# Retiming of the norm turns, final-norm square roots, gate exponentials and gate normalisation in the slot-scheduled layer kernel

A Trainium2 kernel in raw Bass, reviewed for correctness before it was run.

## The reference

~~~python
import jax, jax.numpy as jnp
from jax import lax
import numpy as np
D_MODEL = 1024
BATCH = 1
SEQ = 1024
DEPTH = 1
DEC_BATCH = 1
DEC_SEQ = 32
PAST_LEN = 1024
CHUNK = 64
D_MIX = D_MODEL
D_RET = D_MIX // 2
H_RET = 4
DK_RET = D_RET // H_RET
DV_RET = DK_RET
D_CONV = D_MIX - D_RET
CONV_W = 3
D_IN = 4 * D_RET + 3 * D_CONV
ROPE_THETA = 10000.0
RMS_EPS = 1e-6
PEER_HEADS = 8
N_KEYS = 128
N_EXPERTS = N_KEYS * N_KEYS
PEER_TOPK = 16
D_KEY = 256
D_KEY_HALF = D_KEY // 2
PEER_BLOCK = 256
kernel_name = "hybrid_retention_shortconv_peer_stream_step"
def rms_scale(x):
    xf = x.astype(jnp.float32)
    return xf * lax.rsqrt(jnp.mean(xf * xf, axis=-1, keepdims=True) + RMS_EPS)
def rmsnorm(x, g):
    return (rms_scale(x) * g.astype(jnp.float32)).astype(x.dtype)
def retention_log_decay():
    return np.log1p(-np.exp2(-5.0 - np.arange(H_RET))).astype(np.float32)
def rotary(x, pos):
    half = x.shape[-1] // 2
    inv = ROPE_THETA ** (-jnp.arange(half, dtype=jnp.float32) / half)
    ang = pos.astype(jnp.float32)[:, None] * inv[None, :]
    cos = jnp.cos(ang).astype(x.dtype)
    sin = jnp.sin(ang).astype(x.dtype)
    x1, x2 = x[..., :half], x[..., half:]
    return jnp.concatenate([x1 * cos - x2 * sin, x1 * sin + x2 * cos], axis=-1)
def retention_block(state, q, k, v):
    L = q.shape[2]
    lg = jnp.asarray(retention_log_decay())
    idx = jnp.arange(L, dtype=jnp.float32)
    dist = jnp.abs(idx[:, None] - idx[None, :])
    intra_decay = jnp.exp(lg[:, None, None] * dist).astype(q.dtype)
    q_decay = jnp.exp(lg[:, None] * (idx + 1.0)).astype(q.dtype)
    k_decay = jnp.exp(lg[:, None] * (L - 1.0 - idx)).astype(q.dtype)
    chunk_decay = jnp.exp(lg * L).astype(q.dtype)
    scores = jnp.einsum('bhid,bhjd->bhij', q, k) * intra_decay
    o = (jnp.einsum('bhij,bhje->bhie', scores, v)
         + jnp.einsum('bhid,bhde->bhie', q * q_decay[..., None], state))
    new_state = (chunk_decay[:, None, None] * state
                 + jnp.einsum('bhjd,bhje->bhde', k * k_decay[..., None], v))
    return o, new_state
def retention(state, q, k, v):
    B, H, L, _ = q.shape
    if L <= CHUNK:
        return retention_block(state, q, k, v)
    n = L // CHUNK
    def to_chunks(t):
        return jnp.moveaxis(t.reshape(B, H, n, CHUNK, t.shape[-1]), 2, 0)
    def step(s, qkv):
        o, s_new = retention_block(s, qkv[0], qkv[1], qkv[2])
        return s_new, o
    s_fin, o = lax.scan(step, state, (to_chunks(q), to_chunks(k), to_chunks(v)))
    o = jnp.moveaxis(o, 0, 2).reshape(B, H, L, v.shape[-1])
    return o, s_fin
def short_conv(buf, u, w):
    L = u.shape[1]
    ext = jnp.concatenate([buf.astype(u.dtype), u], axis=1)
    y = w[0] * ext[:, 0:L]
    for j in range(1, CONV_W):
        y = y + w[j] * ext[:, j:j + L]
    return y, ext[:, L:]
def peer(x, wq, keys1, keys2, u_tab, v_tab):
    shp = x.shape
    xt = x.reshape(-1, shp[-1])
    T = xt.shape[0]
    n_blk = -(-T // PEER_BLOCK)
    pad = n_blk * PEER_BLOCK - T
    xt = jnp.pad(xt, ((0, pad), (0, 0))).reshape(n_blk, PEER_BLOCK, shp[-1])
    def block(xb):
        q = (xb @ wq).reshape(PEER_BLOCK, PEER_HEADS, 2, D_KEY_HALF)
        s1 = jnp.einsum('thd,hnd->thn', q[:, :, 0], keys1)
        s2 = jnp.einsum('thd,hnd->thn', q[:, :, 1], keys2)
        v1, i1 = lax.top_k(s1, PEER_TOPK)
        v2, i2 = lax.top_k(s2, PEER_TOPK)
        cand = (v1[..., :, None] + v2[..., None, :]).reshape(PEER_BLOCK, PEER_HEADS, PEER_TOPK * PEER_TOPK)
        cidx = (i1[..., :, None] * N_KEYS + i2[..., None, :]).reshape(PEER_BLOCK, PEER_HEADS, PEER_TOPK * PEER_TOPK)
        top_s, sel = lax.top_k(cand, PEER_TOPK)
        eidx = jnp.take_along_axis(cidx, sel, axis=-1)
        gate = jax.nn.softmax(top_s.astype(jnp.float32), axis=-1).astype(xb.dtype)
        act = jax.nn.gelu(jnp.einsum('td,thkd->thk', xb, u_tab[eidx]))
        return jnp.einsum('thk,thkd->td', gate * act, v_tab[eidx])
    out = lax.map(block, xt)
    return out.reshape(-1, shp[-1])[:T].reshape(shp)
def layer(x, ret_state, conv_buf, pos0, g_mix, w_in, conv_w, w_out, g_ffn, wq, keys1, keys2, u_tab, v_tab):
    B, L, _ = x.shape
    h = rmsnorm(x, g_mix)
    proj = h @ w_in
    q, k, v, g, gb, gc, hc = jnp.split(
        proj, [D_RET, 2 * D_RET, 3 * D_RET, 4 * D_RET, 4 * D_RET + D_CONV, 4 * D_RET + 2 * D_CONV], axis=-1)
    def heads(t):
        return t.reshape(B, L, H_RET, -1).transpose(0, 2, 1, 3)
    pos = pos0 + jnp.arange(L, dtype=jnp.int32)
    q = rotary(heads(q), pos) * (DK_RET ** -0.5)
    k = rotary(heads(k), pos)
    o, ret_new = retention(ret_state, q, k, heads(v))
    o = rms_scale(o).astype(x.dtype)
    o = o.transpose(0, 2, 1, 3).reshape(B, L, D_RET) * jax.nn.silu(g)
    conv_y, conv_new = short_conv(conv_buf, gc * hc, conv_w)
    c = gb * conv_y
    x = x + jnp.concatenate([o, c], axis=-1) @ w_out
    x = x + peer(rmsnorm(x, g_ffn), wq, keys1, keys2, u_tab, v_tab)
    return x, ret_new, conv_new
def setup_inputs(seed: int = 0) -> dict:
    key = jax.random.key(seed)
    ks = jax.random.split(key, 16)
    nrm = jax.random.normal
    f32 = jnp.float32
    return {
        "x_prompt": nrm(ks[0], (BATCH, SEQ, D_MODEL), f32),
        "x_sample": nrm(ks[1], (DEC_BATCH, DEC_SEQ, D_MODEL), f32),
        "state_ret": nrm(ks[2], (DEPTH, DEC_BATCH, H_RET, DK_RET, DV_RET), f32),
        "state_conv": nrm(ks[3], (DEPTH, DEC_BATCH, CONV_W - 1, D_CONV), f32),
        "norm_mix_g": 1.0 + 0.02 * nrm(ks[4], (DEPTH, D_MODEL), f32),
        "w_in": nrm(ks[5], (DEPTH, D_MODEL, D_IN), f32) * D_MODEL ** -0.5,
        "conv_w": nrm(ks[6], (DEPTH, CONV_W, D_CONV), f32) * CONV_W ** -0.5,
        "w_out": nrm(ks[7], (DEPTH, D_MIX, D_MODEL), f32) * D_MIX ** -0.5,
        "norm_ffn_g": 1.0 + 0.02 * nrm(ks[8], (DEPTH, D_MODEL), f32),
        "peer_wq": nrm(ks[9], (DEPTH, D_MODEL, PEER_HEADS * D_KEY), f32) * D_MODEL ** -0.5,
        "peer_keys1": nrm(ks[10], (DEPTH, PEER_HEADS, N_KEYS, D_KEY_HALF), f32) * D_KEY_HALF ** -0.5,
        "peer_keys2": nrm(ks[11], (DEPTH, PEER_HEADS, N_KEYS, D_KEY_HALF), f32) * D_KEY_HALF ** -0.5,
        "peer_u": nrm(ks[12], (DEPTH, N_EXPERTS, D_MODEL), f32) * D_MODEL ** -0.5,
        "peer_v": nrm(ks[13], (DEPTH, N_EXPERTS, D_MODEL), f32) * PEER_HEADS ** -0.5,
        "norm_final_g": 1.0 + 0.02 * nrm(ks[14], (D_MODEL,), f32),
    }
def reference(x_prompt, x_sample, state_ret, state_conv, norm_mix_g, w_in, conv_w, w_out,
              norm_ffn_g, peer_wq, peer_keys1, peer_keys2, peer_u, peer_v, norm_final_g):
    yp, ys = x_prompt, x_sample
    bp = x_prompt.shape[0]
    rp_list, cp_list, rs_list, cs_list = [], [], [], []
    for l in range(DEPTH):
        w = (norm_mix_g[l], w_in[l], conv_w[l], w_out[l], norm_ffn_g[l],
             peer_wq[l], peer_keys1[l], peer_keys2[l], peer_u[l], peer_v[l])
        r0 = jnp.zeros((bp, H_RET, DK_RET, DV_RET), x_prompt.dtype)
        c0 = jnp.zeros((bp, CONV_W - 1, D_CONV), x_prompt.dtype)
        yp, rp, cp = layer(yp, r0, c0, 0, *w)
        ys, rs, cs = layer(ys, state_ret[l].astype(x_sample.dtype), state_conv[l], PAST_LEN, *w)
        rp_list.append(rp)
        cp_list.append(cp)
        rs_list.append(rs)
        cs_list.append(cs)
    y_prompt = rmsnorm(yp, norm_final_g)
    y_sample = rmsnorm(ys, norm_final_g)
    new_state_ret_prompt = jnp.stack(rp_list)
    new_state_conv_prompt = jnp.stack(cp_list)
    new_state_ret_sample = jnp.stack(rs_list)
    new_state_conv_sample = jnp.stack(cs_list)
    return (y_prompt, y_sample, new_state_ret_prompt, new_state_conv_prompt, new_state_ret_sample, new_state_conv_sample)
_drawn_inputs = setup_inputs
def setup_inputs(seed=0):
    import zlib
    import numpy as np
    out = dict(_drawn_inputs(seed))
    spreads = {}
    factors = {'norm_ffn_g': 2.89, 'norm_final_g': 2.874}
    for name, (base, spread) in spreads.items():
        noise = np.random.default_rng([zlib.crc32(name.encode()), seed]).standard_normal(out[name].shape)
        drawn = base * np.exp(spread * noise) if base else spread * noise
        out[name] = __import__('jax').numpy.asarray(drawn.astype(out[name].dtype))
    for name, factor in factors.items():
        out[name] = (out[name] * factor).astype(out[name].dtype)
    return out
~~~

## The kernel before

This version passed the check below.

Parts that the change does not touch are left out, as marked.

~~~python
from contextlib import ExitStack
import concourse.bass as bass
from concourse import mybir
F32 = mybir.dt.float32
I32 = mybir.dt.int32
U32 = mybir.dt.uint32
ALU = mybir.AluOpType
ACT = mybir.ActivationFunctionType
AX_X = mybir.AxisListType.X
P = 128
D = 1024
KC = D // P
SEQ = 1024
DEC = 32
TOK = SEQ + DEC
TILES = SEQ // P
SAMPLE = TILES
H = 4
RET = H * P
CH = (D - RET) // P
PH = 8
BLK = 2 * PH
NK = 128
TOPK = 16
STEPS = PH * TOPK
QUADS = P // DEC
TOTAL = TILES * STEPS + STEPS // QUADS
RING = 7
BUFFERS = 3
UNIT = 256
RET_UNITS = 4 * RET // UNIT
CONV_UNITS = 3 * CH
EPS = 1e-6
LOWEST = -3.0e38
GROUPS = [(0, 1), (2, 3, 4), (5, 6, 7, SAMPLE)]
FIRST = -2 * STEPS
LAST = TOTAL + 16
FIRST_USE = [FIRST + 24, 48, 365]
RET_EVERY = [4, 3, 3]
CONV_EVERY = [4, 4, 4]
MIX_AT = [FIRST + 60, 130, 460]
MIX_EVERY = 21
PASS_EVERY = 16
SECOND_RET = [-139, -118, -114, -110, -106, 0, 1, 3]
SECOND_CONV = [14, 20, 6, 9]
SECOND_CONV_EVERY = [1, 1, 1, 1]
LATER = (4, 6, 7, SAMPLE)
LATER_AT = {4: (374, 11), 6: (654, 16), 7: (775, 10), SAMPLE: (856, 9)}
KEPT = RET // P
FIRST_ROOT = -121
CONSTS_AT = -165
QUADS_AT = 7 * STEPS + 64
QUADS_IN = 0
SPLIT = 2
def rows_of(t):
    return P if t < SAMPLE else DEC
def group_of(t):
    return [j for j, tiles in enumerate(GROUPS) if t in tiles][0]
def width(j):
    return sum(rows_of(t) for t in GROUPS[j])
def column(t):
    return P * (t - GROUPS[group_of(t)][0])
def place(t):
    return GROUPS[group_of(t)].index(t)
def first_use_at(j):
    return FIRST_USE[j]
def conv_at(j):
    return first_use_at(j) + RET_EVERY[j] * RET_UNITS * (1 if j == 0 else len(GROUPS[j])) + 5 * (j == 1)
def mix_at(t):
    return 5 if t == 1 else MIX_AT[group_of(t)] + MIX_EVERY * place(t)
def out_at(t):
    j = group_of(t)
    after = mix_at(SAMPLE) + 22 + 10 * place(t) if j == 2 else mix_at(t) + 22
    return max(after, conv_at(j) + CONV_EVERY[j] * CONV_UNITS + 2 + 10 * place(t))
def x_turn_at(t):
    if t < 2:
        return first_use_at(0) - 4 + 16 * t
    return {2: 40, 3: 45, 4: 48}.get(t, first_use_at(2) - 7 + 4 * place(t))
def x_root_at(t):
    return x_turn_at(t) - 3 if t < 2 else x1_root_at(1) if group_of(t) == 1 else x_turn_at(GROUPS[2][0]) - 3
def x1_root_at(t):
    return {1: out_at(1) + 11, 2: mix_at(4) + 16, 3: out_at(4) + 10, 5: out_at(6) + 10, 7: out_at(SAMPLE) + 10}.get(t, out_at(t) + 10)
def end_of(t):
    return min((t + 1) * STEPS, TOTAL)
def sum_root_at(t):
    return {0: mix_at(2) + 16}.get(t, end_of(t) + 3)
def residual_stays(t):
    return t < 4
def sums_before_x1(t):
    return t - 2
def outs_before_back(t):
    return sum(out_at(u) <= end_of(t) for u in range(TILES + 1))
def sums_before_out(t):
    return sum(end_of(u) < out_at(t) for u in range(TILES + 1))
TURNS = [(x_turn_at(t), t, "x") for t in range(TILES + 1)]
TURNS += [(33, 0, "xn"), (out_at(1) + 15, 1, "xn")]
for j in range(1, len(GROUPS)):
    TURNS += [(out_at(GROUPS[j][-1]) + 12 + 3 * place(t), t, "xn") for t in GROUPS[j]]
TURNS.sort()
def x_turn(t):
    return [x[1:] for x in TURNS].index((t, "x"))
def last_turn_at(j):
    return max(x[0] for x in TURNS if group_of(x[1]) == j and x[2] == "xn")
PASSES = [(0, 0, (0,), -130, 4, 0), (0, 1, (0,), 2, 16, 0), (0, 2, (0,), 13, 3, 1), (0, 3, (0,), 20, 3, 1)]
PASSES += [(0, h, (0, 1), 45 + 14 * (h - 4), 3, 0) for h in range(4, PH)]
PASSES += [(0, h, (1,), 97 + 8 * h, 3, 0) for h in range(4)]
for j in range(1, len(GROUPS)):
    PASSES += [(j, h, GROUPS[j], last_turn_at(j) + 5 + PASS_EVERY * h, 2, 0) for h in range(PH)]
ON_CHIP = {n: p[1] for n, p in enumerate(PASSES) if p[2] == (0,) or p[2] == (1,) and p[1] in (2, 3)}
SCORED = {(2, 3, 4): [(2, 0), (4, 2), (3, 7)], (5, 6, 7, SAMPLE): [(5, 0), (7, 2), (SAMPLE, 4), (6, 7)],
          (0, 1): [(0, 0), (1, 7)], (0,): [(0, 0)], (1,): [(1, 0)]}
SCORES = [(h, t) for _, h, tiles, *_ in PASSES for t, _ in SCORED[tiles]]
def head_of(m):
    j, h = PASSES[m][:2]
    return {0: 2, 2: 0}.get(h, h) if j == 1 else h
def queried_for(h, t):
    return 2 * (pass_of(h, t) + 1)
# ... lines 118 to 121 left out
SECOND_FIRST = [n for n, p in enumerate(PASSES) if p[0] == 1][0]
LEFT_WQ = 6
# ... lines 124 to 130 left out
def scores_at(h, t):
    return keys_at(h, t) + (1 if PASSES[pass_of(h, t)][4] > 2 else 2)
def choose_at(h, t):
    if (h, t) == (1, 0):
        return scores_at(h, t)
# ... lines 136 to 139 left out
CHOICES = sorted(SCORES, key=lambda c: choose_at(*c))
PROMPT = [c for c in CHOICES[1:] if c[1] not in LATER]
# ... lines 142 to 157 left out
def uses_of(j):
    out = []
    for u in range(RET_UNITS):
        if j == 0:
            out.append(("ret", u, 0, first_use_at(0) + RET_EVERY[0] * u))
            out.append(("ret", u, 1, SECOND_RET[u]))
            continue
        for i, t in enumerate(GROUPS[j]):
            out.append(("ret", u, t, first_use_at(j) + RET_EVERY[j] * (u * len(GROUPS[j]) + i)))
    for v in range(CONV_UNITS):
        if j == 0:
# ... lines 169 to 173 left out
USES = [uses_of(j) for j in range(len(GROUPS))]
USES_BEFORE = [sum(len(u) for u in USES[:j]) for j in range(len(GROUPS) + 1)]
# ... lines 176 to 183 left out
def bank_before(j, q):
    return max((p for p in range(q) if bank_index(j, p) == bank_index(j, q)), default=None)
def taken_after(j, q):
    kind, _, t, slot = USES[j][q]
# ... lines 188 to 203 left out
KEPT_CONV = 4
STREAM = sorted(
# ... lines 206 to 212 left out
ITEM = {x[2:]: i for i, x in enumerate(STREAM)}
HELD = ITEM["wout", 1, 0]
ITEM["wout", 2, 0] = HELD
def buffers():
    out = [i % BUFFERS for i in range(HELD + 1)]
    left = [(HELD + 1) % BUFFERS, (HELD + 2) % BUFFERS]
    return out + [left[i % 2] for i in range(len(STREAM) - HELD - 1)]
BUFFER = buffers()
def item_before(i):
    return max((p for p in range(i) if BUFFER[p] == BUFFER[i]), default=None)
def loads_to(i):
    return sum(BUFFER[p] == BUFFER[i] for p in range(i + 1))
def batches_of(t):
    if t == 0:
        return [(h, h) for h in range(PH)]
    if t == 1:
        return [(0, 0), (1, 1), (2, 3), (4, 7)]
    if t in (2, 5):
        return [(0, 1), (2, 3), (4, 5), (6, 7)]
    if t == SAMPLE:
        return [(0, 7)]
    if t == 6:
        return [(0, 1), (2, 3), (4, 7)]
    return [(0, 3), (4, 7)]
GATES = sorted(((t, first, last) for t in range(TILES + 1) for first, last in batches_of(t)),
               key=lambda b: pick(b[2], b[0]))
def gates_ready(t, h):
    return [n for n, b in enumerate(GATES) if b[0] == t and b[1] <= h <= b[2]][0] + 1
def layer_kernel(nc, xT, x, w_ret, w_conv, w_out, wq, keysT, uv, g_mix, g_ffn, g_fin, conv_par,
                 ret_state, cos_sin, decay_p, decay_s, edge_p, edge_s, block_decay, ident, sel, iota,
                 y, out_ret_p, out_ret_s, out_conv_p, out_conv_s):
    with ExitStack() as ctx:
        def sb(name, shape, dt=F32):
            return ctx.enter_context(nc.sbuf_tensor(name, shape, dt))
        def sem(name):
            return ctx.enter_context(nc.semaphore(name))
        wide = max(width(j) for j in range(len(GROUPS)))
        ring = sb("ring", [P, RING, 2 * D])
        w_out_sb = sb("w_out_sb", [P, KEPT, D])
        keys_sb = sb("keys_sb", [P, BLK, NK])
        stream = sb("stream", [P, BUFFERS, 2 * D])
        xn_in = sb("xn_in", [P, KC * wide])
        qkvg = sb("qkvg", [P, 3, 4 * RET])
        conv_out = sb("conv_out", [P, CH, wide])
        conv_tmp = sb("conv_tmp", [P, 2, wide + 4])
        turn = sb("turn", [P, 2 * D])
        gatedT_s = sb("gatedT_s", [P, H, DEC])
        qT = sb("qT", [P, 4 * P])
        scores = sb("scores", [P, 2, NK])
        pairs_left = sb("pairs_left", [P, 2, 2 * NK])
        top_v = sb("top_v", [P, 2, TOPK])
        top_i = sb("top_i", [P, 2, TOPK], U32)
        top_f = sb("top_f", [P, 2, TOPK])
# ... lines 266 to 308 left out
        QW = D // QUADS
        last = stream[:, 0, :]
        spread = last[:, 0:4 * 224].rearrange("p (b c) -> p b c", b=4)
        sel_sb = spread[:, 3, 96:P]
        sel_gate = last[:, 1024:1024 + 2 * DEC].rearrange("p (b c) -> p b c", b=2)
        same_token = last[:, 1152:1152 + P]
        g_fin_last = last[:, 1280:1280 + QW]
        y_last = last[:, 1536:1536 + QW]
        squares_last = last[:, 1792:1792 + QW]
        def xn_of_group(j):
            return xn_in[:, 0:KC * width(j)].rearrange("p (k c) -> p k c", k=KC)
# ... lines 320 to 357 left out
        FIRST_PARTS = [(0, D // 2), (D // 2, 3 * D // 4), (3 * D // 4, D)]
# ... lines 359 to 368 left out
        expert_sum = ctx.enter_context(nc.psum_tensor("expert_sum", [P, D], F32))
        x1_ps = ctx.enter_context(nc.psum_tensor("x1_ps", [P, D], F32))
        tp = ctx.enter_context(nc.psum_tensor("tp", [P, 2, 512], F32))
        mm = ctx.enter_context(nc.psum_tensor("mm", [P, 2, 512], F32))
# ... lines 373 to 428 left out
        tails_ready, tails_out = sem("tails_ready"), sem("tails_out")
        x_squared, x_rooted, x_scaled = sem("x_squared"), sem("x_rooted"), sem("x_scaled")
        projected, act_took, dve_took = sem("projected"), sem("act_took"), sem("dve_took")
        TAKEN = dict(act=act_took, dve=dve_took)
# ... lines 433 to 455 left out
        CONSTS = [
# ... lines 457 to 487 left out
        def _(sp):
# ... lines 489 to 504 left out
            def load_x_ahead(t):
                n, j = rows_of(t), group_of(t)
                yield mix_at(1) + 20 if t == 4 else first_use_at(j) - (26 if t < 5 else 32)
                if residual_stays(t):
                    if t == 2:
# ... lines 510 to 517 left out
                else:
                    sp.wait_ge(x1_ready, GROUPS[j][0])
                    sp.wait_ge(xnT_copied, 2 * turns_before(first_use_at(j) - 32))
                if t == SAMPLE:
                    sp.wait_ge(sum_started, 3)
# ... lines 523 to 581 left out
            def load_consts():
# ... lines 583 to 612 left out
                load_pieces(third_wq[0], wq[4], third_wq_in)
                yield mix_at(1) + 3
                sp.wait_ge(rotated, 2)
                load_pieces(fourth_wq[0][:1], wq[6][:, 0:H, :], fourth_wq_in)
# ... lines 617 to 626 left out
            def load_x(t):
# ... lines 628 to 634 left out
                elif t in (4, 7):
                    yield end_of(t - 4) + 2
                    sp.wait_ge(sum_started, sums_before_x1(t))
                    wait(sp, xn_placed, t - 4)
                else:
                    yield mix_at(SAMPLE) + 20
                    sp.wait_ge(gated, SAMPLE + 1)
                sp.dma_start(x1_of(t)[0:n, :], x[rows, :]).then_inc(x_in[t], 16)
            def load_cs(t):
                if t < 2:
                    return
                n, r = rows_of(t), place(t)
                yield mix_at(t) - (16 if r else 10)
                sp.wait_ge(rotated, t)
                if t == 2:
# ... lines 650 to 668 left out
            def store_states():
# ... lines 670 to 673 left out
                sp.dma_start(out_conv_s, new_tail[:, :, 1, :]).then_inc(tails_out, 16)
                yield mix_at(SAMPLE) + 20
                sp.wait_ge(gated, TILES + 1)
                sp.dma_start(out_ret_p, state_p[:, :, :]).then_inc(state_out, 16)
# ... lines 678 to 689 left out
        def _(pool):
            for g in range(TOTAL):
                t, k = tile_of(g)
                if t == SAMPLE:
# ... lines 694 to 703 left out
                else:
                    pool.wait_ge(projected, use_at(0, "ret", g, 1) + 1)
                late = g - (TOTAL - SPLIT)
                if late >= 0:
                    pool.wait_ge(split_idx, 2)
# ... lines 709 to 718 left out
        def _(act):
# ... lines 720 to 722 left out
            def norm(t):
                n, r = rows_of(t), t
                root = 10 + place(t)
                yield x_root_at(t) - (0 if t < 2 else (8, 6, 3)[place(t)] if t < 5 else 9 - 2 * place(t))
                x_loaded(act, t)
                wait(act, x1_ready, (0, 1, GROUPS[2][0])[group_of(t)])
                if r == 0:
                    act.wait_ge(root_table, 1)
                else:
                    wait(act, x_scaled, 2 * GROUPS[group_of(t)][0])
                act.activation(squares_of(t)[0:n, :], x_of(t)[0:n, :], ACT.Square,
                               accum_out=stat[0:n, root:root + 1]).then_inc(x_squared, 1)
# ... lines 735 to 738 left out
            def projection(j):
                for q, (kind, unit, t, slot) in enumerate(USES[j]):
# ... lines 741 to 763 left out
                    if t == 0:
                        act.wait_ge(x_scaled, 1)
                        act.activation(dst[:, at:at + UNIT], bank[:, 0:UNIT], ACT.Copy,
                                       scale=first_rstd).then_inc(act_took, 1)
                        continue
                    act.activation(dst[0:n, at:at + UNIT], bank[0:n, 0:UNIT], ACT.Copy).then_inc(act_took, 1)
            def retention(t):
                n, r, j = rows_of(t), t, group_of(t)
                at = mix_at(t)
                yield at
                act.wait_ge(act_took, taken(j, use_at(j, "ret", RET_UNITS - 1, t))[1])
# ... lines 775 to 839 left out
            def queries():
                for m, (j, h, tiles, *_) in enumerate(PASSES):
                    yield copy_at(m)
                    act.wait_ge(silu_done, sum(mix_at(t) < copy_at(m) for t in range(TILES + 1)))
                    w = pass_width(m)
                    if m == 0:
# ... lines 846 to 851 left out
                    wait(act, keyed, score(h, tiles[0]) - 1)
                    if w <= 2 * P:
                        act.activation(qT[:, :].rearrange("p (s c) -> p s c", s=2)[:, :, 0:w],
                                       mm[:, PASSES[m][5], :].rearrange("p (s c) -> p s c", s=2)[:, :, 0:w],
                                       ACT.Copy).then_inc(query_copied, 1)
                    else:
                        for s in range(2):
                            act.activation(queryT(m, s), query_bank(m, s), ACT.Copy).then_inc(query_copied, 1)
            def score_copies():
                for c, (h, t) in enumerate(SCORES):
                    if c == 0:
                        continue
                    n = rows_of(t)
                    yield scores_at(h, t)
                    act.wait_ge(keyed, c)
                    if t not in LATER:
                        wait(act, scores_read, prompt(h, t))
                    scored = tp[0:n, c % 2, 0:2 * NK].rearrange("p (s k) -> p s k", s=2)
                    if PASSES[pass_of(h, t)][2] == (0,):
                        act.wait_ge(first_rooted, 1)
                        act.activation(scores_of(t, h), scored, ACT.Copy, scale=stat[:, 5:6]).then_inc(keyed_copied, 1)
                        continue
                    act.activation(scores_of(t, h)[0:n, :, :], scored, ACT.Copy).then_inc(keyed_copied, 1)
            def exponentials():
                for t, first, last in GATES:
                    n = rows_of(t)
                    yield choose_at(last, t) + (5 if (t, last) == (0, 3) else 6)
                    act.wait_ge(exp_in, pick(last, t) + 1)
                    g = gate[0:n, t % 5, first * TOPK:(last + 1) * TOPK]
                    if (t, last) == (0, 0):
                        act.wait_ge(first_rooted, 1)
                        act.activation(g, g, ACT.Exp, scale=stat[:, 5:6]).then_inc(exp_done, 1)
                        continue
                    act.activation(g, g, ACT.Exp).then_inc(exp_done, 1)
            def quads():
                yield QUADS_AT
                y_stored(act, 6)
                act.wait_ge(xn_ready, SAMPLE + 1)
                for q in range(QUADS):
                    act.activation(xn[q * DEC:(q + 1) * DEC, SAMPLE % 2, :], turned_of(SAMPLE)[0:DEC, :],
                                   ACT.Copy).then_inc(quads_xn, 1)
            def finish(t):
                n = rows_of(t)
                yield end_of(t)
                if t == SAMPLE:
                    act.activation(stat[:, 8:9], eps_sb[:, :], ACT.Sqrt).then_inc(last_table, 1)
                    yield end_of(t) + 3
                    act.wait_ge(last_table, 1)
                    act.wait_ge(slot_free, end_of(t))
                    act.activation(squares_last, last_bank, ACT.Square,
                                   accum_out=stat[:, 6:7]).then_inc(sum_squared, 1)
                    act.wait_ge(last_sum, 1)
                    act.activation(stat[:, 7:8], x1_ps[:, 0:1], ACT.Sqrt, bias=eps_sb[:, :],
# ... lines 905 to 908 left out
                    return
                act.wait_ge(slot_free, end_of(t))
                act.activation(sum_T[t][:, :, :], expert_sum[:, :].rearrange("p (k t) -> p k t", k=KC),
                               ACT.Copy).then_inc(sum_copied, 1)
                yield end_of(t) + 3
                act.wait_ge(sum_back, t + 1)
                act.activation(xn[0:n, t % 2, :], x1_ps[0:n, :], ACT.Square,
# ... lines 916 to 927 left out
            def selected(k):
                act.activation(sel_gate[:, k % 2, :], sel_sb, ACT.Copy,
                               scale=gate[:, QUADS_IN, k:k + 1]).then_inc(weighed, 1)
            for g in range(TOTAL):
                t, k = tile_of(g)
                d = dots[:, g % RING:g % RING + 1]
# ... lines 934 to 940 left out
                if t == SAMPLE:
# ... lines 942 to 945 left out
                    act.activation(spread[:, k % 3, 96:P], sel_gate[:, k % 2, :], ACT.Copy,
                                   scale=d).then_inc(scaled, 1)
                    if g + 1 < TOTAL:
                        selected(k + 1)
                    advance(programs, g)
# ... lines 951 to 960 left out
                advance(programs, g)
            for slot in range(TOTAL, LAST + 1):
                advance(programs, slot)
        @block.tensor
        def _(pe):
# ... lines 966 to 986 left out
            def projection(j):
                xnj = xn_of_group(j)
                w = width(j)
                for q, (kind, unit, t, slot) in enumerate(USES[j]):
# ... lines 991 to 995 left out
                    elif j:
                        by_act, by_dve = taken_all(j - 1)
                        pe.wait_ge(act_took, by_act)
                        pe.wait_ge(dve_took, by_dve)
                        pe.wait_ge(query_copied, copied(max(m for m, p in enumerate(PASSES) if p[3] < first_use_at(j)
                                                            and (p[5] == 1 or pass_width(m) > 2 * P))))
                    if before is None and j and bank_index(j, q) in (3, 4):
# ... lines 1003 to 1056 left out
            def retention(t):
                n, r, j = rows_of(t), t, group_of(t)
                at = mix_at(t)
                yield at + 3
                if r == 0:
# ... lines 1062 to 1155 left out
            def turn_round(c):
# ... lines 1157 to 1165 left out
                scores_left_tp(scores_before(slot))
                retained = [t0 for t0 in range(TILES + 1) if mix_at(t0) + 15 <= slot]
                if retained:
                    pe.wait_ge(ret_squared, max(retained) + 1)
                for i in range(2):
                    yield slot + i
                    if c == 0:
                        pe.wait_ge(x_in[0], 16)
                    elif of == "x":
                        pe.wait_ge(x_scaled, 2 * t + i + 1)
                    for k in range(4 * i, 4 * i + 4):
                        ins = pe.transpose(tp[:, i, k % 4 * P:k % 4 * P + n], src[0:n, k * P:(k + 1) * P],
# ... lines 1178 to 1213 left out
            def scoring():
                for c, (h, t) in enumerate(SCORES):
# ... lines 1216 to 1226 left out
                    pe.wait_ge(xnT_copied, 2 * turns_before(keys_at(h, t)))
                    scores_left_tp(max(c - 1, 1))
                    retained = [t0 for t0 in range(TILES + 1) if mix_at(t0) + 15 <= keys_at(h, t)]
                    pe.wait_ge(ret_squared, max(retained) + 1)
                    at = column(t) - column(PASSES[m][2][0])
                    for s in range(2):
# ... lines 1233 to 1242 left out
            def back(t):
                yield end_of(t) + 1
                if t == SAMPLE:
                    pe.wait_ge(y_ready, t)
# ... lines 1247 to 1266 left out
            def rstd_row():
                yield first_use_at(0) + 2 * RET_EVERY[0] - 1
                pe.wait_ge(x_scaled, 2)
                pe.matmul(x1_ps[:, 0:P], ones, rstd_diag, start=True, stop=True).then_inc(first_row, 1)
            programs = started(warm_up(), rstd_row(), *[back(t) for t in range(TILES + 1)],
# ... lines 1272 to 1275 left out
            for slot in range(FIRST, 0):
                advance(programs, slot)
            for g in range(TOTAL):
                advance(programs, g)
                t, k = tile_of(g)
# ... lines 1281 to 1300 left out
                pe.wait_ge(scaled, g + 1)
                if t == SAMPLE:
                    if g >= TOTAL - SPLIT:
                        pe.wait_ge(last_v_in[g - (TOTAL - SPLIT)], 16)
                    spread_sum(spread[:, k % 3, :], P, ring[:, g % RING, D:], False, g + 1 == TOTAL).then_inc(slot_free, 1)
                    continue
                for c in range(KC):
                    ins = pe.matmul(expert_sum[:, c * P:(c + 1) * P], ring[:, g % RING, D + c * P:D + (c + 1) * P],
                                    ident_sb[:, :], is_transpose=True, start=False, stop=(g + 1 == end_of(t)),
                                    skip_group_check=True)
                ins.then_inc(slot_free, 1)
            for slot in range(TOTAL, LAST + 1):
                advance(programs, slot)
        @block.vector
        def _(dve):
            done = [0]
            def op(ins):
                ins.then_inc(dve_op, 1)
                done[0] += 1
            def settle():
                dve.wait_ge(dve_op, done[0])
            dve.memset(eps_sb[:, :], EPS).then_inc(eps_set, 1)
            dve.memset(state_p[:, :, :], 0.0).then_inc(state_set, 1)
            op(dve.memset(new_tail[:, :, 0, :], 0.0))
            def norm(t):
                n, r, j, c = rows_of(t), t, group_of(t), x_turn(t)
                yield x_turn_at(t) - 1
                if r == 0:
                    op(dve.memset(ones, 1.0))
                    for i in range(2):
                        if i == 0:
                            dve.wait_ge(g_mix_in, 16)
                        dve.wait_ge(xnT_ready, i + 1)
                        dve.tensor_tensor(xn_of_group(0)[:, i * 4:(i + 1) * 4, 0:P],
                                          tp[:, i, :].rearrange("p (h c) -> p h c", h=4),
                                          bc(g_mix_sb[:, i * 4:(i + 1) * 4], 2, P), ALU.mult).then_inc(xnT_copied, 1)
                    dve.wait_ge(x_rooted, 1)
                    dve.reciprocal(first_rstd, stat[:, 10:11]).then_inc(x_scaled, 1)
                    dve.wait_ge(x_scaled, 1)
                    dve.wait_ge(ident_in, 16)
                    settle()
                    dve.tensor_scalar(rstd_diag, ident_sb[:, :], first_rstd, None, ALU.mult).then_inc(x_scaled, 1)
                    yield first_use_at(0) + 2 * RET_EVERY[0]
                    dve.wait_ge(first_row, 1)
                    dve.wait_ge(xnT_copied, 2)
                    dve.tensor_tensor(first_hat, xn_of_group(0)[:, :, 0:P], bc(x1_ps[:, 0:P], 1, KC),
                                      ALU.mult).then_inc(first_hat_ready, 1)
                    return
                dve.wait_ge(x_rooted, r + 1)
                op(dve.reciprocal(stat[0:n, 9:10], stat[0:n, 10 + place(t):11 + place(t)]))
                settle()
                for i in range(2):
                    cols = slice(i * D // 2, (i + 1) * D // 2)
                    dve.tensor_scalar(x_hat_of(t)[0:n, cols], x_of(t)[0:n, cols], stat[0:n, 9:10], None,
                                      ALU.mult).then_inc(x_scaled, 1)
                for i in range(2):
                    yield x_turn_at(t) + 2 + i
                    wait(dve, projected, USES_BEFORE[j])
                    if j > 1:
                        dve.wait_ge(queried, 2 * passes_before(first_use_at(j)))
                    dve.wait_ge(xnT_ready, 2 * c + i + 1)
                    dve.tensor_tensor(xn_of_group(j)[:, i * 4:(i + 1) * 4, column(t):column(t) + n],
                                      tp[:, i, :].rearrange("p (h c) -> p h c", h=4)[:, :, 0:n],
                                      bc(g_mix_sb[:, i * 4:(i + 1) * 4], 2, n), ALU.mult).then_inc(xnT_copied, 1)
            def conv(j):
                for t, c in channels_of(j):
                    w, sample = width(j) if j else P, SAMPLE in GROUPS[j]
                    first = P * (t or 0)
                    prompt = w - DEC * sample
                    length = prompt + (2 + DEC) * sample
                    pieces = [(0, prompt, 0), (prompt, w, 2)] if sample else [(0, w, 0)]
                    qc, qh, qb = (use_at(j, kind, 3 * c + i, t) for i, kind in enumerate("ChB"))
                    behind = 4 if t != 1 else 1
                    yield USES[j][qh][3] + behind
                    if j == 0 and c == 0:
                        dve.wait_ge(par_in, 16)
                    if j == 1 and c == 0:
                        dve.wait_ge(queried, queried_for(3, 1))
                    settle()
                    op(dve.tensor_copy(taps[:, 0:2], new_tail[:, c, 0, :]))
                    if sample:
                        op(dve.tensor_copy(taps[:, prompt + 2:prompt + 4], par[:, c, 3:5]))
                    dve.wait_ge(projected, USES_BEFORE[j] + qh + 1)
# ... lines 1384 to 1415 left out
            def retention(t):
                n, r, j = rows_of(t), t, group_of(t)
                at = mix_at(t)
                edge = edge_s_sb if t == SAMPLE else edge_p_sb
                decay = decay_s_sb if t == SAMPLE else decay_p_sb
# ... lines 1421 to 1429 left out
                else:
                    dve.wait_ge(cs_in, 16 * max(r, 1))
                cs = cs_of(t)
                dve.wait_ge(act_took, taken(j, use_at(j, "ret", 3, t))[1])
# ... lines 1434 to 1515 left out
            def place_xn(t):
                yield end_of(t - 1) - 6
                y_stored(dve, t - 2)
                root = 14 + t
                dve.scalar_tensor_tensor(xn[:, t % 2, :], x1_of(t), stat[:, root:root + 1], g_ffn_sb[:, :],
                                         ALU.mult, ALU.mult).then_inc(xn_placed, 1)
            def best16(values, indices, s, rest, read=None):
                op(dve.max(values[:, 0:8], s))
                settle()
                op(dve.max_index(indices[:, 0:8], values[:, 0:8], s))
# ... lines 1526 to 1529 left out
                else:
                    ins.then_inc(scores_read, 1)
                    dve.wait_ge(scores_read, read)
                op(dve.max(values[:, 8:16], rest))
                settle()
                op(dve.max_index(indices[:, 8:16], values[:, 8:16], rest))
            def first_choice():
                yield choose_at(0, 0)
                half = TOPK // 2
                few = left[:, 0:half * half]
                few_hot = pairs_left[:, 0, 0:2 * half * half]
                for s in range(2):
                    dve.wait_ge(first_keyed, s + 1)
                    values, scored = top_v[:, s, 0:half], tp[:, s, 0:NK]
                    op(dve.max(values, scored))
                    settle()
                    op(dve.max_index(top_i[:, s, 0:half], values, scored))
# ... lines 1547 to 1555 left out
                settle()
                op(dve.max(best_v[:, 0:half], few))
                settle()
                op(dve.max_index(best_i[:, 0:half], best_v[:, 0:half], few))
# ... lines 1560 to 1574 left out
                for s in range(2):
                    values, scored, rest = top_v[:, s, :], tp[:, s, 0:NK], left[:, s * NK:(s + 1) * NK]
                    dve.match_replace(rest, values[:, 0:8], scored, LOWEST).then_inc(first_read, 1)
                    dve.wait_ge(first_read, s + 1)
                    op(dve.max(values[:, 8:16], rest))
                    settle()
                    op(dve.max_index(top_i[:, s, 8:16], values[:, 8:16], rest))
# ... lines 1582 to 1589 left out
                settle()
                op(dve.max(best_v[:, part], left))
                settle()
                op(dve.max_index(best_i[:, part], best_v[:, part], left))
# ... lines 1594 to 1610 left out
            def choices():
                for h, t in CHOICES[1:]:
                        n, c, at = rows_of(t), score(h, t), choose_at(h, t)
                        tv, ti, tf, bv, bi = top_v[0:n], top_i[0:n], top_f[0:n], best_v[0:n], best_i[0:n]
                        for s in range(2):
# ... lines 1616 to 1627 left out
                        best16(bv, bi, pairs[0:n].rearrange("p i j -> p (i j)"), left[0:n])
                        settle()
                        yield at + 4
                        if (h, t) == (0, GROUPS[1][0]):
                            dve.wait_ge(queried, queried_for(2, 1))
                        dve.tensor_tensor(gate[0:n, t % 5, h * TOPK:(h + 1) * TOPK], bv,
                                          bv[:, 0:1].broadcast_to([n, TOPK]), ALU.subtract).then_inc(exp_in, 1)
                        op(dve.tensor_single_scalar(half_i[0:n, :, 0], bi, 4, ALU.logical_shift_right))
                        op(dve.tensor_single_scalar(half_i[0:n, :, 1], bi, 15, ALU.bitwise_and))
                        settle()
                        op(dve.tensor_copy(half_f[0:n], half_i[0:n]))
                        settle()
                        hot3 = hot[0:n].rearrange("p (a b) -> p a b", b=TOPK)
                        hot4 = hot[0:n].rearrange("p (k s b) -> p k s b", k=TOPK, s=2)
                        op(dve.tensor_tensor(hot3, bc(iota_sb[0:n, :], 1, 2 * TOPK),
                                             bc(half_f[0:n].rearrange("p k s -> p (k s)"), 2, TOPK), ALU.is_equal))
                        settle()
                        yield at + 5
                        op(dve.tensor_tensor(hot4, hot4, bc(tf, 1, TOPK), ALU.mult))
                        settle()
                        op(dve.tensor_reduce(pick_f[0:n], hot[0:n].rearrange("p (k b) -> p k b", k=TOPK), AX_X, ALU.add))
                        settle()
                        dve.tensor_copy(idx[0:n, t % 5, h * TOPK:(h + 1) * TOPK], pick_f[0:n]).then_inc(chosen, 1)
            def gates():
                for b, (t, first, last) in enumerate(GATES):
                    n, heads = rows_of(t), last - first + 1
                    yield choose_at(last, t) + 8
                    dve.wait_ge(exp_done, b + 1)
                    g = gate[0:n, t % 5, first * TOPK:(last + 1) * TOPK].rearrange("p (h k) -> p h k", k=TOPK)
                    op(dve.tensor_reduce(reduced[0:n, 0, 0:heads], g, AX_X, ALU.add))
                    settle()
                    op(dve.reciprocal(reduced[0:n, 1, 0:heads], reduced[0:n, 0, 0:heads]))
                    settle()
                    dve.tensor_tensor(g, g, bc(reduced[0:n, 1, 0:heads], 2, TOPK), ALU.mult).then_inc(gate_ready, 1)
            def quads():
                yield QUADS_AT
                dve.wait_ge(queried, 2 * len(PASSES))
                dve.memset(spread[:, :, 0:96], 0.0).then_inc(last_zeroed, 1)
                dve.memset(spread[:, :, P:], 0.0).then_inc(last_zeroed, 1)
                steps = STEPS // QUADS
                dve.wait_ge(chosen, PH * (TILES + 1))
                dve.wait_ge(gate_ready, len(GATES))
                for q in range(QUADS):
                    rows, cols = slice(q * DEC, (q + 1) * DEC), slice(q * steps, (q + 1) * steps)
                    dve.tensor_copy(idx[rows, QUADS_IN, 0:steps], idx[0:DEC, SAMPLE % 5, cols]).then_inc(quads_idx, 1)
                    dve.tensor_copy(gate[rows, QUADS_IN, 0:steps], gate[0:DEC, SAMPLE % 5, cols]).then_inc(quads_gate, 1)
                dve.wait_ge(quads_idx, QUADS)
                for h in range(2):
                    dve.tensor_scalar(split_rows[:, h, :], idx[:, QUADS_IN, steps - SPLIT:steps], 2.0, float(h),
                                      ALU.mult, ALU.add).then_inc(split_idx, 1)
            def finish(t):
                n = rows_of(t)
                yield sum_root_at(t) + 2
# ... lines 1681 to 1697 left out
            for slot in range(FIRST, 0):
                advance(programs, slot)
            for g in range(TOTAL):
                t, k = tile_of(g)
                if k == 0:
# ... lines 1703 to 1712 left out
                advance(programs, g)
            for slot in range(TOTAL, LAST + 1):
                advance(programs, slot)
_OUTS = [("y", (TOK, D)), ("ret_p", (P, H, P)), ("ret_s", (P, H, P)), ("conv_p", (P, CH, 2)), ("conv_s", (P, CH, 2))]
def constants():
# ... lines 1718 to 1736 left out
    sel = np.tile(np.eye(DEC, dtype=f), (QUADS, 1))
    iota = np.tile(np.arange(TOPK, dtype=f), (P, 1))
    return dict(cos_sin=cos_sin, decay_p=dp, decay_s=ds, edge_p=ep, edge_s=es, ident=eye, sel=sel, iota=iota), (cp, cs)
def kernel(x_prompt, x_sample, state_ret, state_conv, norm_mix_g, w_in, conv_w, w_out, norm_ffn_g, peer_wq,
# ... lines 1741 to 1770 left out
    for name, v in data.items():
        v = np.ascontiguousarray(v)
        arrays[f"in_{name}"] = v
        aps[name] = nc.dram_tensor(f"in_{name}", v.shape, mybir.dt.from_np(v.dtype), kind="ExternalInput").ap()
    outs = [nc.dram_tensor(f"out_{n}", s, F32, kind="ExternalOutput").ap() for n, s in _OUTS]
# ... lines 1776 to 1786 left out
~~~

## The change

The change shifts work between slots of the hand-made schedule so that engines wait less on each other and ScalarE switches less between square roots and exponentials. Tile 2's input norm and turn move later, the copies of group 2's turned input move one slot back, and most final-norm roots move from three to six slots after a tile's end. The last exponential of tile 3 moves to a quieter place, and gate normalisation now follows the exponential's slot through the shared helper `exp_at`. A wait on `x_scaled` orders the reuse of the reciprocal's column between consecutive tiles.

~~~diff
--- before.py
+++ after.py
@@ -74,17 +74,17 @@
     return max(after, conv_at(j) + CONV_EVERY[j] * CONV_UNITS + 2 + 10 * place(t))
 def x_turn_at(t):
     if t < 2:
         return first_use_at(0) - 4 + 16 * t
-    return {2: 40, 3: 45, 4: 48}.get(t, first_use_at(2) - 7 + 4 * place(t))
+    return {2: 41, 3: 45, 4: 48}.get(t, first_use_at(2) - 7 + 4 * place(t))
 def x_root_at(t):
     return x_turn_at(t) - 3 if t < 2 else x1_root_at(1) if group_of(t) == 1 else x_turn_at(GROUPS[2][0]) - 3
 def x1_root_at(t):
     return {1: out_at(1) + 11, 2: mix_at(4) + 16, 3: out_at(4) + 10, 5: out_at(6) + 10, 7: out_at(SAMPLE) + 10}.get(t, out_at(t) + 10)
 def end_of(t):
     return min((t + 1) * STEPS, TOTAL)
 def sum_root_at(t):
-    return {0: mix_at(2) + 16}.get(t, end_of(t) + 3)
+    return {0: mix_at(2) + 16, 3: end_of(3) + 3, SAMPLE: TOTAL + 3}.get(t, end_of(t) + 6)
 def residual_stays(t):
     return t < 4
 def sums_before_x1(t):
     return t - 2
@@ -235,8 +235,10 @@
         return [(0, 1), (2, 3), (4, 7)]
     return [(0, 3), (4, 7)]
 GATES = sorted(((t, first, last) for t in range(TILES + 1) for first, last in batches_of(t)),
                key=lambda b: pick(b[2], b[0]))
+def exp_at(t, last):
+    return choose_at(last, t) + {(0, 3): 5, (3, 7): 14}.get((t, last), 6)
 def gates_ready(t, h):
     return [n for n, b in enumerate(GATES) if b[0] == t and b[1] <= h <= b[2]][0] + 1
 def layer_kernel(nc, xT, x, w_ret, w_conv, w_out, wq, keysT, uv, g_mix, g_ffn, g_fin, conv_par,
                  ret_state, cos_sin, decay_p, decay_s, edge_p, edge_s, block_decay, ident, sel, iota,
@@ -874,9 +876,9 @@
                     act.activation(scores_of(t, h)[0:n, :, :], scored, ACT.Copy).then_inc(keyed_copied, 1)
             def exponentials():
                 for t, first, last in GATES:
                     n = rows_of(t)
-                    yield choose_at(last, t) + (5 if (t, last) == (0, 3) else 6)
+                    yield exp_at(t, last)
                     act.wait_ge(exp_in, pick(last, t) + 1)
                     g = gate[0:n, t % 5, first * TOPK:(last + 1) * TOPK]
                     if (t, last) == (0, 0):
                         act.wait_ge(first_rooted, 1)
@@ -1323,9 +1325,9 @@
             dve.memset(state_p[:, :, :], 0.0).then_inc(state_set, 1)
             op(dve.memset(new_tail[:, :, 0, :], 0.0))
             def norm(t):
                 n, r, j, c = rows_of(t), t, group_of(t), x_turn(t)
-                yield x_turn_at(t) - 1
+                yield x_turn_at(t) - (0 if t == 2 else 1)
                 if r == 0:
                     op(dve.memset(ones, 1.0))
                     for i in range(2):
                         if i == 0:
@@ -1346,16 +1348,17 @@
                     dve.tensor_tensor(first_hat, xn_of_group(0)[:, :, 0:P], bc(x1_ps[:, 0:P], 1, KC),
                                       ALU.mult).then_inc(first_hat_ready, 1)
                     return
                 dve.wait_ge(x_rooted, r + 1)
+                dve.wait_ge(x_scaled, 2 * r)
                 op(dve.reciprocal(stat[0:n, 9:10], stat[0:n, 10 + place(t):11 + place(t)]))
                 settle()
                 for i in range(2):
                     cols = slice(i * D // 2, (i + 1) * D // 2)
                     dve.tensor_scalar(x_hat_of(t)[0:n, cols], x_of(t)[0:n, cols], stat[0:n, 9:10], None,
                                       ALU.mult).then_inc(x_scaled, 1)
                 for i in range(2):
-                    yield x_turn_at(t) + 2 + i
+                    yield x_turn_at(t) + (3 if j == 2 else 2) + i
                     wait(dve, projected, USES_BEFORE[j])
                     if j > 1:
                         dve.wait_ge(queried, 2 * passes_before(first_use_at(j)))
                     dve.wait_ge(xnT_ready, 2 * c + i + 1)
@@ -1650,9 +1653,9 @@
                         dve.tensor_copy(idx[0:n, t % 5, h * TOPK:(h + 1) * TOPK], pick_f[0:n]).then_inc(chosen, 1)
             def gates():
                 for b, (t, first, last) in enumerate(GATES):
                     n, heads = rows_of(t), last - first + 1
-                    yield choose_at(last, t) + 8
+                    yield max(exp_at(t, last) + 3, choose_at(last, t) + 8)
                     dve.wait_ge(exp_done, b + 1)
                     g = gate[0:n, t % 5, first * TOPK:(last + 1) * TOPK].rearrange("p (h k) -> p h k", k=TOPK)
                     op(dve.tensor_reduce(reduced[0:n, 0, 0:heads], g, AX_X, ALU.add))
                     settle()
~~~

## The check

The check is the build for the chip, then a run in the instruction-level simulator with its race detector on. The run must end, and the outputs must be finite and agree with the reference within bounds. The ways it can end:

A. it passes
B. a data race: two accesses to the same memory (SBUF, PSUM or DRAM) that nothing orders, a PSUM bank conflict among them
C. a semaphore race: a wait that different increments can meet, or an increment or clear that is not ordered with a wait and can change what the wait sees
D. deadlock or hang: instructions wait on each other for ever, whether the build finds the cycle, the simulator stops, or the run times out
E. NaN or inf turns up in an output or on the way
F. wrong values: finite, but they differ from the reference by more than the check allows
G. a read of memory that was never written or still holds another tile's data, or an access out of bounds
H. the build refuses the kernel: no space, an operand or instruction that the hardware rules do not allow, or a check of the builder such as low-precision accumulation
I. the chip stops the program with an error

## The review, before the run

Each engine runs its queue in program order, so a slot change reorders instructions. The risks are a wait that sits ahead of the work that feeds it, and an ordering that only the old slots gave.

**stat[:, 9:10].** `norm(6)` starts at slot 361, and `norm(5)`'s second copy is now at 362. Its first copy proves only the first `tensor_scalar` finished. The new `dve.wait_ge(x_scaled, 2 * r)` covers the second. Tile 0 gives two increments (reciprocal and `rstd_diag`) and every later tile gives two, so exactly 2r exist before tile r. Starts are -237, -221, 41, 44, 47, 357, 361, 365, 369, in tile order, so the wait can be met. Only VectorE increments it.

**x_hat_of.** `norm(6)` now writes before `norm(5)`'s second turn is known to be read. That needs separate buffers for neighbours. The old group 1 already needed this: `norm(4)` started at 47, ahead of `norm(3)`'s copy at 48. The group 2 mapping itself is not shown.

**tp and the turns.** Tile 2's turn takes PE slots 41 and 42, and `(42, 1, "xn")` takes 42 and 43. `TURNS` keeps its order, so the indices hold. Slot 42 is now a tie, harmless if turns advance in index order. Tile 2's copies run at 43 and 44. If the xn copy is also on VectorE two slots after its turn, it ties at 44. If it were listed before `norm`, it would wait on a PE turn that itself waits for tile 2's copy. This is the place that deserves the least trust.

**Group 2 copies.** They fall at 361/362, 365/366, 369/370 and 373/374. First projections are at 365, 368, 371 and 374. Only the sample's pair meets its use in the same slot. PE has then finished step 373, and a ring of 7 lets VectorE run past 374.

**x1_ps.** `back(t)` fills it at `end_of(t) + 1`, ScalarE squares at +3, the root is now at +6 and VectorE's `finish` at +8. Output projections at 175 to 195 and 545 to 575 miss the moved windows. Tiles 0, 3 and the sample keep their old values. Tile 2's window, 385 to 392, lies inside group 2's projections. A PE wait on `y_ready` there could stall if its slot were 385, because gathers reach only seven steps past the last freed step. At 386 the ring just reaches 392. A ScalarE take queued before the root could also block. The bank map is hidden.

**xn as y buffer.** `finish(t)` at +8 is far ahead of `place_xn(t + 2)` at `end_of(t + 1) - 6`. `finish(6)` at 904 precedes the quads at 960.

**Gates.** `max(exp_at + 3, choose + 8)` gives choose+9 for ordinary batches, choose+8 for (0,3) and choose+17 for (3,7). Estimating choose as pass start + 12, tile 2's first batch lands at 255 against need 256, and tile 5's at 638 against 640. Tile 3's last batch lands near 366 against 448. The next entry, tile 4 head 3, is chosen at 374 + 33 = 407, so the sequential generators are not held back. `GATES` order is unchanged, so `exp_done` and `gate_ready` counts match.

**Numerics and shapes.** No operand, dtype, shape or formula changes. The gate region for tile 3, `t % 5 == 3`, is not reused until the sample.

The visible suspicions close on counts or slack. What remains is program order at ties and the hidden bank map.

A 0.66, B 0.12, C 0.03, D 0.14, E 0.01, F 0.02, G 0.01, H 0.01, I 0.00

Forecast: A.

## The result

The version passed the check. It also gave the right result on a Trainium2 chip.

## An earlier try

An earlier version of this change failed with a data race:

~~~text
RaceCondition: Single-core race (core 0)
WRITE(stat) without proper synchronization with prior op READ(stat) which is DVE instruction #1842, but this WRITE is only synchronized with DVE instructions through #1841.
Prior Instruction I-27531 : DVE TensorScalarPtr out=[dt.float32@qkvg_set+4608:[[6144, 128], [1, 512]]] in=[dt.float32@qkvg_set+4608:[[6144, 128], [1, 512]], dt.float32@stat_set+9:[[24, 128], [1, 1]]] op0=AluOpType.mult reverse0=False op1=AluOpType.bypass reverse1=False apply_transpose=False is_tensor_scalar_addr=False is_scalar_tensor_tensor=False is_tensor_tensor_scan=False negate_second_output=False  update:S[x_scaled]++1
Current Instruction I-27545 : DVE Reciprocal wait:S[x_rooted]>=7 out=[dt.float32@stat_set+9:[[24, 128], [1, 1]]] in=[dt.float32@stat_set+11:[[24, 128], [1, 1]]]  update:S[dve_op]++1
~~~

From that version to this one:

~~~diff
--- before.py
+++ after.py
@@ -1343,18 +1343,19 @@
                     settle()
                     dve.tensor_scalar(rstd_diag, ident_sb[:, :], first_rstd, None, ALU.mult).then_inc(x_scaled, 1)
                     yield first_use_at(0) + 2 * RET_EVERY[0]
                     dve.wait_ge(first_row, 1)
                     dve.wait_ge(xnT_copied, 2)
                     dve.tensor_tensor(first_hat, xn_of_group(0)[:, :, 0:P], bc(x1_ps[:, 0:P], 1, KC),
                                       ALU.mult).then_inc(first_hat_ready, 1)
                     return
                 dve.wait_ge(x_rooted, r + 1)
+                dve.wait_ge(x_scaled, 2 * r)
                 op(dve.reciprocal(stat[0:n, 9:10], stat[0:n, 10 + place(t):11 + place(t)]))
                 settle()
                 for i in range(2):
                     cols = slice(i * D // 2, (i + 1) * D // 2)
                     dve.tensor_scalar(x_hat_of(t)[0:n, cols], x_of(t)[0:n, cols], stat[0:n, 9:10], None,
                                       ALU.mult).then_inc(x_scaled, 1)
                 for i in range(2):
                     yield x_turn_at(t) + (3 if j == 2 else 2) + i
                     wait(dve, projected, USES_BEFORE[j])
~~~

## Which parts matter

Each of these was run through the same check:

- the change without its part at lines 78 to 78 (from `return {2: 40, 3: 45, 4: 48}.get(t, first_use_at(2) - 7 + 4 * place(t)`) of the kernel before: passed the check
- the change without its part at lines 86 to 86 (from `return {0: mix_at(2) + 16}.get(t, end_of(t) + 3)`) of the kernel before: passed the check
- the change without its part at lines 1350 to 1350 (from `op(dve.reciprocal(stat[0:n, 9:10], stat[0:n, 10 + place(t):11 + place(`) of the kernel before: failed with a data race ("RaceCondition: Single-core race (core 0) / WRITE(stat) without proper synchronization with prior op READ(stat) which is DVE instruction #1842, but this WRITE is only synchronized with DVE instructions through #1841. / Prior Instruction I-27531 : DVE TensorScalarPtr out=[dt.float32@qkvg_set+4608:[[6144, 128], [1, 512]]] in=[dt.float32@qkvg_set+4608:[[6144, 128], [1, 512]], dt.float32@stat_set+9:[[24, 128], [1, 1]]] op0=AluOpType.mult reverse0=False op1=AluOpType.bypass reverse1=False apply_transpose=False is_tensor_scalar_addr=False is_scalar_tensor_tenso")

## Why

The place that decided the outcome is the shared column `stat[:, 9:10]`. From tile 1 on, `norm(t)` writes it with a reciprocal, and two `tensor_scalar` instructions then read it for the two halves of the row. The next tile's `norm` writes the same column again.

In the old schedule tile 5's turn was at slot 358, with its copies at 360 and 361, and tile 6's `norm` started at 361. The second copy waits for the second half of the turn. TensorE starts that half only after `pe.wait_ge(x_scaled, 2 * t + i + 1)`, which for tile 5 and i = 1 is 12. Twelve increments mean that both readers have finished. If the copy goes first at the tie on 361, it covers tile 6's reciprocal by accident of timing.

The new line `yield x_turn_at(t) + (3 if j == 2 else 2) + i` puts the copies at 361 and 362. At tile 6's start only the first copy can have been passed. It proves `x_scaled` at 11, which is the first reader alone.

The earlier try failed on exactly this. Its reciprocal waits `x_rooted` for 7, so r is 6, and it reads `stat` offset 11, which is place 1. The unordered reader is a 512-column multiply by offset 9, which increments `x_scaled`. The report says that the write is synchronised only one instruction short of that reader.

`dve.wait_ge(x_scaled, 2 * r)` closes it. Tile 0 gives two increments, from its reciprocal and `rstd_diag`, and every other tile gives two. Before tile 6 there are therefore 12, and all must have landed. The starts run in tile order (-237, -221, 41, 44, 47, 357, 361, 365, 369), so the awaited increments stand earlier in VectorE's own queue and the wait cannot block for ever. A count of `2 * r - 1` would leave the last reader open again, and one above `2 * r` would wait for increments that come later in the same queue (neither was run).

The other retimed places rest on these points:

- **Group 2 copies.** They still wait for `projected`, `queried` and `xnT_ready`. The waits themselves are unchanged, but later slots move them in VectorE's queue: a tile's second copy now stands behind the start of the next tile's `norm`, which is what uncovered the column.
- **Tile 2's turn.** The move from 40 to 41 keeps the order of `TURNS`. The change without this part also passed, so the check passes with either value.
- **Final roots.** The move from +3 to +6 also passed when left out. VectorE's part follows through `yield sum_root_at(t) + 2`; the slot of ScalarE's root is among the lines not printed.
- **Tile 3's last exponential.** `exp_at` gives choose+14 and the gate slot becomes choose+17. The `GATES` order is the same in both loops, so `exp_done` still counts b + 1. Had the gate kept +8, VectorE would reach its wait six slots before ScalarE's exponential. Whether that stalls was not run.

Some things are not settled. Before the change, group 1 already started `norm(4)` at 47, in the same slot as `norm(3)`'s first copy and ahead of its second at 48, and that version passed. Something else must have ordered the column there, and the printed lines do not show what. The exponential, gate and copy slots were not removed one at a time, and no run shows what each retiming gains.

## On a chip

This version gave the right result on a Trainium2 chip, but one right result cannot prove that every ordering holds. The Trainium skill's page "VectorE: DVE Perf Modes" says that the flush after each VectorE instruction does not make a same-engine read-after-write safe. For the write-after-read closed here nothing shown tells whether the chip would go wrong without the wait, since no chip run of the earlier try is given.

## The review in hindsight

The forecast was right, and the paragraph on `stat[:, 9:10]` holds the deciding point: "Its first copy proves only the first `tensor_scalar` finished. The new `dve.wait_ge(x_scaled, 2 * r)` covers the second." That is the hazard which the earlier try hit, found from slots 361 and 362 and closed by counting 2r increments.

There is one gap, which does not touch the forecast because the new wait covers every tile from tile 1 on. The review saw that "`norm(4)` started at 47, ahead of `norm(3)`'s copy at 48", but used it only for `x_hat_of`. The same slots raise the same question for `stat[:, 9:10]` in the old group 1, which passed without the wait. Asking it there would have shown that no printed line of the old `norm` waits for `norm(3)`'s last reader of the column ahead of `norm(4)`'s reciprocal.

The tie at slot 44, named as the place of least trust, did no harm, and the run without the move of tile 2's turn also passed. The 0.14 for a deadlock rested on lines that were not printed.

## What to carry to other kernels

When a schedule is retimed, list every small scratch column that successive trips share, and find for each the wait that proves the last reader done. A wait reached through another engine may prove only the first of two readers, and moving it by one slot can uncover the second. Check whether such reuse waits for a count that cannot be reached until every reader has finished, and, where the readers sit in the waiting engine's own queue, that all the awaited increments stand earlier in it.
